# Handing the low-part weight split of the gated-linear-attention input units and the output projection wholly to the Vector engine

A Trainium2 kernel in raw Bass, reviewed for correctness before it was run.

## The reference

~~~python
import jax, jax.numpy as jnp
from jax import lax
import numpy as np
import math
D_MODEL = 1024
BATCH = 1
SEQ = 256
DEPTH = 2
N_MIXERS = 2
N_META = 16
N_HEADS = 16
QK_NOPE_DIM = 64
QK_ROPE_DIM = 32
QK_HEAD_DIM = QK_NOPE_DIM + QK_ROPE_DIM
V_HEAD_DIM = 64
Q_LORA_RANK = 384
KV_LORA_RANK = 256
ROPE_THETA = 10000.0
Q_BLOCK = 128
POOL_WINDOWS = (2, 4, 8, 16)
N_POOL_GROUPS = len(POOL_WINDOWS)
POOL_GROUP_DIM = D_MODEL // N_POOL_GROUPS
D_FF = 2816
CONV_WIDTH = 3
NORM_EPS = 1e-6
N_MLA_LAYERS = len(range(0, DEPTH, N_MIXERS))
N_POOL_LAYERS = DEPTH - N_MLA_LAYERS
def rmsnorm(x, g):
    xf = x.astype(jnp.float32)
    y = xf * lax.rsqrt(jnp.mean(xf * xf, axis=-1, keepdims=True) + NORM_EPS)
    return (y * g.astype(jnp.float32)).astype(x.dtype)
def rope_tables(length):
    inv = 1.0 / (ROPE_THETA ** (jnp.arange(0, QK_ROPE_DIM, 2, dtype=jnp.float32) / QK_ROPE_DIM))
    ang = jnp.arange(length, dtype=jnp.float32)[:, None] * inv[None, :]
    return jnp.cos(ang), jnp.sin(ang)
def apply_rope(x, cos, sin):
    xf = x.astype(jnp.float32)
    x1, x2 = jnp.split(xf, 2, axis=-1)
    c = cos[None, :, None, :]
    s = sin[None, :, None, :]
    return jnp.concatenate([x1 * c - x2 * s, x2 * c + x1 * s], axis=-1).astype(x.dtype)
def mla_mixer(h, w_dqkv, q_norm, w_uq, kv_norm, w_ukv, w_o, cos, sin):
    B, L, _ = h.shape
    a = h @ w_dqkv
    c_q, c_kv, k_rope = jnp.split(a, [Q_LORA_RANK, Q_LORA_RANK + KV_LORA_RANK], axis=-1)
    c_q = rmsnorm(c_q, q_norm)
    c_kv = rmsnorm(c_kv, kv_norm)
    q = (c_q @ w_uq).reshape(B, L, N_HEADS, QK_HEAD_DIM)
    q = jnp.concatenate([q[..., :QK_NOPE_DIM], apply_rope(q[..., QK_NOPE_DIM:], cos, sin)], axis=-1)
    kv = (c_kv @ w_ukv).reshape(B, L, N_HEADS, QK_NOPE_DIM + V_HEAD_DIM)
    k_nope, v = jnp.split(kv, [QK_NOPE_DIM], axis=-1)
    k_rope = apply_rope(k_rope[:, :, None, :], cos, sin)
    k = jnp.concatenate([k_nope, jnp.broadcast_to(k_rope, (B, L, N_HEADS, QK_ROPE_DIM))], axis=-1)
    scale = QK_HEAD_DIM ** -0.5
    outs = []
    for start in range(0, L, Q_BLOCK):
        end = start + Q_BLOCK
        qb = q[:, start:end]
        kb = k[:, :end]
        vb = v[:, :end]
        s = jnp.einsum('bqhd,bkhd->bhqk', qb, kb).astype(jnp.float32) * scale
        mask = jnp.arange(start, end)[:, None] >= jnp.arange(end)[None, :]
        s = jnp.where(mask[None, None], s, -jnp.inf)
        p = jax.nn.softmax(s, axis=-1).astype(vb.dtype)
        outs.append(jnp.einsum('bhqk,bkhd->bqhd', p, vb))
    o = jnp.concatenate(outs, axis=1).reshape(B, L, N_HEADS * V_HEAD_DIM)
    return o @ w_o
def pool_mixer(h, w_group, scale):
    B, L, D = h.shape
    hf = h.astype(jnp.float32).reshape(B, L, N_POOL_GROUPS, POOL_GROUP_DIM)
    csum = jnp.cumsum(hf, axis=1)
    t = jnp.arange(1, L + 1, dtype=jnp.float32)
    means = []
    for g, w in enumerate(POOL_WINDOWS):
        cg = csum[:, :, g, :]
        prev = jnp.pad(cg[:, :L - w], ((0, 0), (w, 0), (0, 0)))
        cnt = jnp.minimum(t, float(w))[None, :, None]
        means.append((cg - prev) / cnt)
    pooled = jnp.stack(means, axis=2)
    mixed = (pooled - hf).astype(h.dtype)
    y = jnp.einsum('blgc,gcd->blgd', mixed, w_group).reshape(B, L, D)
    return y * scale
def conv_ffn(h, w_up, conv_w, conv_b, w_down):
    L = h.shape[1]
    u = h @ w_up
    up = jnp.pad(u, ((0, 0), (CONV_WIDTH - 1, 0), (0, 0)))
    u = conv_b + sum(conv_w[j] * up[:, j:j + L] for j in range(CONV_WIDTH))
    gate, val = jnp.split(u, 2, axis=-1)
    return (jax.nn.silu(gate) * val) @ w_down
def first_inputs(seed: int = 0) -> dict:
    key = jax.random.key(seed)
    ks = jax.random.split(key, 24)
    f32 = jnp.float32
    def nrm(k, shape, fan_in):
        return jax.random.normal(k, shape, f32) * (fan_in ** -0.5)
    def gain(k, shape, s=0.05):
        return 1.0 + s * jax.random.normal(k, shape, f32)
    return {
        "x": jax.random.normal(ks[0], (BATCH, SEQ, D_MODEL), f32),
        "meta_tokens": jax.random.normal(ks[1], (N_META, D_MODEL), f32),
        "norm_mix_pre": gain(ks[2], (DEPTH, D_MODEL)),
        "norm_mix_post": gain(ks[3], (DEPTH, D_MODEL)),
        "norm_ffn_pre": gain(ks[4], (DEPTH, D_MODEL)),
        "norm_ffn_post": gain(ks[5], (DEPTH, D_MODEL)),
        "mla_w_dqkv": nrm(ks[6], (N_MLA_LAYERS, D_MODEL, Q_LORA_RANK + KV_LORA_RANK + QK_ROPE_DIM), D_MODEL),
        "mla_q_norm": gain(ks[7], (N_MLA_LAYERS, Q_LORA_RANK)),
        "mla_w_uq": nrm(ks[8], (N_MLA_LAYERS, Q_LORA_RANK, N_HEADS * QK_HEAD_DIM), Q_LORA_RANK),
        "mla_kv_norm": gain(ks[9], (N_MLA_LAYERS, KV_LORA_RANK)),
        "mla_w_ukv": nrm(ks[10], (N_MLA_LAYERS, KV_LORA_RANK, N_HEADS * (QK_NOPE_DIM + V_HEAD_DIM)), KV_LORA_RANK),
        "mla_w_o": nrm(ks[11], (N_MLA_LAYERS, N_HEADS * V_HEAD_DIM, D_MODEL), N_HEADS * V_HEAD_DIM),
        "pool_w_group": nrm(ks[12], (N_POOL_LAYERS, N_POOL_GROUPS, POOL_GROUP_DIM, POOL_GROUP_DIM), POOL_GROUP_DIM),
        "pool_scale": gain(ks[13], (N_POOL_LAYERS, D_MODEL), 0.1),
        "ffn_w_up": nrm(ks[14], (DEPTH, D_MODEL, 2 * D_FF), D_MODEL),
        "ffn_conv_w": nrm(ks[15], (DEPTH, CONV_WIDTH, 2 * D_FF), CONV_WIDTH),
        "ffn_conv_b": 0.01 * jax.random.normal(ks[16], (DEPTH, 2 * D_FF), f32),
        "ffn_w_down": nrm(ks[17], (DEPTH, D_FF, D_MODEL), D_FF),
    }
def first_block(x, meta_tokens, norm_mix_pre, norm_mix_post, norm_ffn_pre, norm_ffn_post,
              mla_w_dqkv, mla_q_norm, mla_w_uq, mla_kv_norm, mla_w_ukv, mla_w_o,
              pool_w_group, pool_scale, ffn_w_up, ffn_conv_w, ffn_conv_b, ffn_w_down):
    B, S, D = x.shape
    L = N_META + S
    L_pad = -(-L // Q_BLOCK) * Q_BLOCK
    meta = jnp.broadcast_to(meta_tokens.astype(x.dtype)[None], (B, N_META, D))
    h = jnp.concatenate([meta, x, jnp.zeros((B, L_pad - L, D), x.dtype)], axis=1)
    cos, sin = rope_tables(L_pad)
    for i in range(DEPTH):
        j = i // N_MIXERS
        a = rmsnorm(h, norm_mix_pre[i])
        if i % N_MIXERS == 0:
            m = mla_mixer(a, mla_w_dqkv[j], mla_q_norm[j], mla_w_uq[j], mla_kv_norm[j],
                          mla_w_ukv[j], mla_w_o[j], cos, sin)
        else:
            m = pool_mixer(a, pool_w_group[j], pool_scale[j])
        h = h + rmsnorm(m, norm_mix_post[i])
        f = conv_ffn(rmsnorm(h, norm_ffn_pre[i]), ffn_w_up[i], ffn_conv_w[i], ffn_conv_b[i], ffn_w_down[i])
        h = h + rmsnorm(f, norm_ffn_post[i])
    return h[:, N_META:L]
DEPTH_2 = 1
GLA_HEADS = 4
GLA_DK = 64
GLA_DV = 128
GLA_QK_DIM = GLA_HEADS * GLA_DK
GLA_V_DIM = GLA_HEADS * GLA_DV
GATE_RANK = 16
GATE_NORMALIZER = 16.0
CHUNK = 64
CONV_DIM = 512
IN_SPLITS = (GLA_QK_DIM, GLA_QK_DIM, GLA_V_DIM, GLA_V_DIM, GATE_RANK, CONV_DIM, CONV_DIM, CONV_DIM)
IN_DIM = sum(IN_SPLITS)
MIX_DIM = GLA_V_DIM + CONV_DIM
FFN_HIDDEN = int(math.ceil(8 * D_MODEL / 3 / 256) * 256)
PLE_DIM = 256
def _rmsnorm(x, g):
    xf = x.astype(jnp.float32)
    xf = xf * lax.rsqrt(jnp.mean(xf * xf, axis=-1, keepdims=True) + NORM_EPS)
    return (xf * g.astype(jnp.float32)).astype(x.dtype)
def _gla_chunked(q, k, v, log_a):
    b_, s_, h_, dk = q.shape
    dv = v.shape[-1]
    n = s_ // CHUNK
    def to_chunks(t):
        return t.reshape(b_, n, CHUNK, h_, t.shape[-1]).transpose(1, 0, 3, 2, 4)
    causal = jnp.tril(jnp.ones((CHUNK, CHUNK), dtype=bool))[:, :, None]
    def step(state, inp):
        qc, kc, vc, gc = inp
        bcum = jnp.cumsum(gc, axis=2)
        diff = bcum[:, :, :, None, :] - bcum[:, :, None, :, :]
        decay = jnp.where(causal, jnp.exp(jnp.where(causal, diff, 0.0)), 0.0)
        scores = jnp.einsum('bhtd,bhsd,bhtsd->bhts', qc, kc, decay)
        o_intra = jnp.einsum('bhts,bhsv->bhtv', scores, vc)
        o_inter = jnp.einsum('bhtd,bhdv->bhtv', qc * jnp.exp(bcum), state)
        b_last = bcum[:, :, -1, :]
        k_dec = kc * jnp.exp(b_last[:, :, None, :] - bcum)
        new_state = jnp.exp(b_last)[..., None] * state + jnp.einsum('bhsd,bhsv->bhdv', k_dec, vc)
        return new_state, o_intra + o_inter
    s0 = jnp.zeros((b_, h_, dk, dv), jnp.float32)
    _, o = lax.scan(step, s0, (to_chunks(q), to_chunks(k), to_chunks(v), to_chunks(log_a)))
    return o.transpose(1, 0, 3, 2, 4).reshape(b_, s_, h_, dv)
def _causal_depthwise_conv(u, w):
    return lax.conv_general_dilated(
        u, w[:, None, :].astype(u.dtype), window_strides=(1,),
        padding=[(CONV_WIDTH - 1, 0)],
        dimension_numbers=('NWC', 'WIO', 'NWC'),
        feature_group_count=u.shape[-1])
def second_inputs(seed: int = 0) -> dict:
    key = jax.random.key(seed)
    ks = jax.random.split(key, 20)
    nrm = lambda k, shape, scale: jax.random.normal(k, shape, jnp.float32) * scale
    gain = lambda k, shape: 1.0 + 0.05 * jax.random.normal(k, shape, jnp.float32)
    return {
        "x": nrm(ks[0], (BATCH, SEQ, D_MODEL), 1.0),
        "p": nrm(ks[1], (DEPTH_2, BATCH, SEQ, PLE_DIM), 1.0),
        "ln1_g": gain(ks[2], (DEPTH_2, D_MODEL)),
        "w_in": nrm(ks[3], (DEPTH_2, D_MODEL, IN_DIM), D_MODEL ** -0.5),
        "w_gate_up": nrm(ks[4], (DEPTH_2, GATE_RANK, GLA_QK_DIM), GATE_RANK ** -0.5),
        "b_gate": nrm(ks[5], (DEPTH_2, GLA_QK_DIM), 0.1),
        "conv_w": nrm(ks[6], (DEPTH_2, CONV_WIDTH, CONV_DIM), CONV_WIDTH ** -0.5),
        "gn_g": gain(ks[7], (DEPTH_2, GLA_DV)),
        "w_out": nrm(ks[8], (DEPTH_2, MIX_DIM, D_MODEL), MIX_DIM ** -0.5),
        "ln2_g": gain(ks[9], (DEPTH_2, D_MODEL)),
        "w_gate_upffn": nrm(ks[10], (DEPTH_2, D_MODEL, 2 * FFN_HIDDEN), D_MODEL ** -0.5),
        "w_down": nrm(ks[11], (DEPTH_2, FFN_HIDDEN, D_MODEL), FFN_HIDDEN ** -0.5),
        "ln3_g": gain(ks[12], (DEPTH_2, D_MODEL)),
        "w_ple_gate": nrm(ks[13], (DEPTH_2, D_MODEL, D_MODEL), D_MODEL ** -0.5),
        "w_ple_proj": nrm(ks[14], (DEPTH_2, PLE_DIM, D_MODEL), PLE_DIM ** -0.5),
        "lnf_g": gain(ks[15], (D_MODEL,)),
    }
def second_block(x, p, ln1_g, w_in, w_gate_up, b_gate, conv_w, gn_g, w_out, ln2_g,
              w_gate_upffn, w_down, ln3_g, w_ple_gate, w_ple_proj, lnf_g):
    b_, s_, _ = x.shape
    offsets = list(np.cumsum(IN_SPLITS)[:-1])
    h = x
    for i in range(DEPTH_2):
        u = _rmsnorm(h, ln1_g[i])
        proj = u @ w_in[i]
        q, k, v, g, g_lr, cb, cc, cx = jnp.split(proj, offsets, axis=-1)
        gate_logits = (g_lr @ w_gate_up[i] + b_gate[i]).astype(jnp.float32)
        log_a = jax.nn.log_sigmoid(gate_logits) / GATE_NORMALIZER
        qh = q.astype(jnp.float32).reshape(b_, s_, GLA_HEADS, GLA_DK) * (GLA_DK ** -0.5)
        kh = k.astype(jnp.float32).reshape(b_, s_, GLA_HEADS, GLA_DK)
        vh = v.astype(jnp.float32).reshape(b_, s_, GLA_HEADS, GLA_DV)
        ah = log_a.reshape(b_, s_, GLA_HEADS, GLA_DK)
        o = _gla_chunked(qh, kh, vh, ah).astype(x.dtype)
        gh = g.reshape(b_, s_, GLA_HEADS, GLA_DV)
        o = _rmsnorm(o, gn_g[i]) * jax.nn.silu(gh)
        o = o.reshape(b_, s_, GLA_V_DIM)
        y = cb * _causal_depthwise_conv(cc * cx, conv_w[i])
        mix = jnp.concatenate([o, y], axis=-1) @ w_out[i]
        h = h + mix
        u2 = _rmsnorm(h, ln2_g[i])
        a, bb = jnp.split(u2 @ w_gate_upffn[i], 2, axis=-1)
        h = h + (jax.nn.silu(a) * bb) @ w_down[i]
        u3 = _rmsnorm(h, ln3_g[i])
        gate = jax.nn.sigmoid(u3 @ w_ple_gate[i])
        h = h + gate * (p[i] @ w_ple_proj[i])
    return _rmsnorm(h, lnf_g)
def setup_inputs(seed=0):
    out = dict(first_inputs(seed))
    for name, value in second_inputs(seed + 1).items():
        if name != "x":
            out[name + "_2"] = value
    return out
def reference(
    x, meta_tokens, norm_mix_pre, norm_mix_post, norm_ffn_pre, norm_ffn_post, mla_w_dqkv,
    mla_q_norm, mla_w_uq, mla_kv_norm, mla_w_ukv, mla_w_o, pool_w_group, pool_scale, ffn_w_up,
    ffn_conv_w, ffn_conv_b, ffn_w_down, p_2, ln1_g_2, w_in_2, w_gate_up_2, b_gate_2, conv_w_2,
    gn_g_2, w_out_2, ln2_g_2, w_gate_upffn_2, w_down_2, ln3_g_2, w_ple_gate_2, w_ple_proj_2,
    lnf_g_2,
):
    x = first_block(
        x, meta_tokens, norm_mix_pre, norm_mix_post, norm_ffn_pre, norm_ffn_post, mla_w_dqkv,
        mla_q_norm, mla_w_uq, mla_kv_norm, mla_w_ukv, mla_w_o, pool_w_group, pool_scale,
        ffn_w_up, ffn_conv_w, ffn_conv_b, ffn_w_down,
    )
    return second_block(
        x, p_2, ln1_g_2, w_in_2, w_gate_up_2, b_gate_2, conv_w_2, gn_g_2, w_out_2, ln2_g_2,
        w_gate_upffn_2, w_down_2, ln3_g_2, w_ple_gate_2, w_ple_proj_2, lnf_g_2,
    )
_drawn_inputs = setup_inputs
def setup_inputs(seed=0):
    import zlib
    import numpy as np
    out = dict(_drawn_inputs(seed))
    spreads = {}
    factors = {'ffn_conv_b': 4.541, 'b_gate_2': 7.221, 'gn_g_2': 7.096, 'ln2_g_2': 3.187, 'ln3_g_2': 8.0}
    for name, (base, spread) in spreads.items():
        noise = np.random.default_rng([zlib.crc32(name.encode()), seed]).standard_normal(out[name].shape)
        drawn = base * np.exp(spread * noise) if base else spread * noise
        out[name] = __import__('jax').numpy.asarray(drawn.astype(out[name].dtype))
    for name, factor in factors.items():
        out[name] = (out[name] * factor).astype(out[name].dtype)
    return out
~~~

## The kernel before

This version passed the check below.

Parts that the change does not touch are left out, as marked.

~~~python
from contextlib import ExitStack
import numpy as np
import concourse.bass as bass
from concourse import mybir
F32 = mybir.dt.float32
F32R = mybir.dt.float32r
BF16 = mybir.dt.bfloat16
I32 = mybir.dt.int32
ALU = mybir.AluOpType
ACT = mybir.ActivationFunctionType
AX = mybir.AxisListType.X
BY_SQRT = ("c", "post0", "fpost0", "post1", "fpost1", "out")
LOOPED = ("e", "fpost0", "fpost1")
P = 128
D = 1024
DC = D // P
META, SEQ = 16, 256
T1 = META + SEQ
HISTORY = 2
FF = 2816
FC = FF // P
NH, NOPE, ROPE, VD = 16, 64, 32, 64
QR, KVR = 384, 256
QC, KC = QR // P, KVR // P
TQ = 96
QT = [(0, 96), (96, 96), (192, 80)]
TT = [(0, P), (P, P), (2 * P, T1 - 2 * P)]
WIN_AT = [0, T1, T1 + (T1 - P)]
WIN = T1 + (T1 - P) + (T1 - 2 * P)
PTOFF = [0, T1, T1 + 176]
SCALE = float(NOPE + ROPE) ** -0.5
EPS = 1e-6
WINDOWS = (2, 4, 8, 16)
GH, GDK, GDV = 4, 64, 128
FAR, DIAGONAL = 7, 8
LEVEL_ORDER = [DIAGONAL] + list(range(8))
FIRST_LEVEL = LEVEL_ORDER[0]
LEVEL_BEFORE = {b: a for a, b in zip(LEVEL_ORDER, LEVEL_ORDER[1:])}
SLOT = 24 * P
UV_BANKS = (6, 7, 4, 5, 6, 7)
WO_BANKS = ((0, 2), (1, 3), (4, 5), (0, 2))
NORM_BANK, R_BANK = 6, 7
GUESS, GUESS_A, GUESS_B = 0x5F1FFFF9, 0.703952253, 2.38924456
FACTOR = -GUESS_A * 3.0 / 8.0
PIECES = DC // 2
OVER_D, OVER_Q, OVER_KV, OVER_HEAD = range(4)
MEAN_OF = (D, QR, KVR, GDV)
PCOLS = {}
def _place(names):
    at = 0
    for name, n in names:
        PCOLS[name] = at
        at += n
    return at
NPAR = _place([("mix_pre0", 8), ("mix_pre1", 8), ("mix_post0", 8), ("mix_post1", 8),
               ("ffn_pre0", 8), ("ffn_pre1", 8), ("ffn_post0", 8), ("ffn_post1", 8),
               ("q_norm", QC), ("kv_norm", KC), ("pool_scale", 8),
               ("cw0", 3 * 2 * FC), ("cw1", 3 * 2 * FC), ("cb0", 2 * FC), ("cb1", 2 * FC),
               ("ln1", 8), ("ln2", 8), ("ln3", 8), ("lnf", 8),
               ("b_gate", 2), ("conv2", 12), ("gn", 1)])
STREAM = [
    ("dq", 1, 24, 3, "v"), ("dkv", 1, 16, 2, "v"), ("dkr", 1, 16, 2, "v"),
    ("uqn", 1, 24, 8, "a"), ("uqr", 1, 24, 8, "v"), ("uk", 1, 16, 8, "a"), ("uv", 1, 16, 6, "v"),
    ("wo", 4, 16, 2, "a"),
    ("up0", FC, 16, 2, "v"), ("down0", DC, 22, 1, "a"),
    ("pool", 1, 16, 2 * len(TT) + 8, "a"),
    ("up1", FC, 16, 2, "v"), ("down1", DC, 22, 1, "a"),
    ("gin_a", 1, 24, 3, "v"), ("gin_k", 1, 16, 2, "v"), ("gin_v", 2, 16, 2, "a"),
    ("gin_g", 2, 16, 2, "v"), ("gin_c", 4, 24, 3, "v"),
    ("wout", 4, 16, 2, "v"),
    ("pproj", 1, 16, 8, "a"),
    ("up2", FC, 16, 2, "v"), ("down2", DC, 22, 1, "v"),
    ("pgate", 4, 16, 2, "v"),
]
FIRST_UNIT, FIRST_BLOCK, UNITS, BLOCKS = {}, {}, [], []
for _name, _units, _tiles, _blocks, _eng in STREAM:
    FIRST_UNIT[_name], FIRST_BLOCK[_name] = len(UNITS), len(BLOCKS)
    for _u in range(_units):
        _n = len(UNITS)
        for _b in range(_blocks):
            _bank = UV_BANKS[_b] if _name == "uv" else WO_BANKS[_u][_b] if _name == "wo" else (3 * (_n % 2) + _b) % 6
            BLOCKS.append(dict(unit=_n, eng=_eng, bank=_bank,
                               freed=1 + sum(1 for x in BLOCKS if x["eng"] == _eng)))
        UNITS.append(dict(name=_name, u=_u, tiles=_tiles, first=len(BLOCKS) - _blocks, blocks=_blocks))
BY_NAME = {s[0]: s for s in STREAM}
for _i, _x in enumerate(BLOCKS):
    _x["before"] = next((j for j in range(_i - 1, -1, -1) if BLOCKS[j]["bank"] == _x["bank"]), None)
def pool_share(n):
    return n == FIRST_UNIT["up0"] or UNITS[n]["name"] not in ("uqn", "uqr", "uk", "uv", "up0", "up1", "gin_k")
def pool_counts(n):
    first = n
    while first > 0 and not pool_share(first - 1):
        first -= 1
    return n - first + 1
def vector_cols(n):
    if not pool_share(n):
        return UNITS[n]["tiles"] * P
    return UNITS[n]["tiles"] * P // 3 if UNITS[n]["name"] == "uqn" else (3 * UNITS[n]["tiles"] // 4) * P
class Steps:
    def __init__(self, engine, sem, marks):
        self.engine, self.sem, self.marks = engine, sem, marks
        self.n, self.i = 0, None
    def enter(self, label, i):
        self.label, self.i, self.base = label, i, self.n
        self.stride = self.marks.get(("stride", self.engine, label), 1)
    def leave(self, iterations):
        stride = self.n - self.base
        self.marks[("stride", self.engine, self.label)] = stride
        self.n, self.i = self.base + stride * iterations, None
    def step(self, name=None):
        self.n += 1
        if name is not None:
            self.marks[name] = (self.engine, self.n, self.label if self.i is not None else None)
        return self.sem, 1
    def now(self):
        return self.sem, self.n if self.i is None else self.i * self.stride + self.n
def program(nc, dram, marks, final):
    ctx = ExitStack()
    with ctx:
        def sb(name, shape, dt=F32, stack=None):
            return (stack or ctx).enter_context(nc.sbuf_tensor(name, shape, dt))
        def sem(name):
            return ctx.enter_context(nc.semaphore(name))
        step_sems = {e: sem(f"{e}_steps") for e in ("vector", "scalar", "pool", "tensor")}
        def done(name, i=None):
            engine, n, loop = marks.get(name, ("scalar", 1, None))
            stride = marks.get(("stride", engine, loop), 1)
            if final and name not in marks:
                raise KeyError(name)
            if isinstance(i, tuple):
                i, n = i[0], n - i[1] * stride
            return step_sems[engine], n if i is None else i * stride + n
        products = sem("products")
        high_parts, low_parts_v, low_parts_g = sem("high_parts"), sem("low_parts_v"), sem("low_parts_g")
        freed = {"v": sem("freed_v"), "a": sem("freed_a")}
        loaded = [sem("weights_loaded_0"), sem("weights_loaded_1")]
        tables_in = sem("tables_in")
        h_in = [sem(f"h_in_{c}") for c in range(PIECES)]
        pieces_in = [sem(f"first_unit_in_{c}") for c in range(PIECES - 1)]
        gains_in = sem("first_gains_in")
        p_in = sem("p_in")
        k_rope_in = sem("k_rope_in")
        q_rope_in = [sem(f"q_rope_in_{i}") for i in range(4)]
        out_written = sem("out_written")
        raw = [sb(f"raw{s}", [P, SLOT]) for s in range(2)]
        wh = [sb(f"w_high{s}", [P, SLOT], F32R) for s in range(2)]
        wl = [sb(f"w_low{s}", [P, SLOT], F32R) for s in range(2)]
        par = sb("par", [P, NPAR])
        ident = sb("ident", [P, P])
        ones = sb("ones", [P, P])
        h = sb("h", [P, DC, T1])
        m = sb("m", [P, DC, T1])
        uh = sb("u_high", [P, DC, T1], F32R)
        ul = sb("u_low", [P, DC, T1], F32R)
        acc = sb("acc", [P, 2, 3 * P])
        sq = sb("sq", [P, 2, 3 * P])
        rows = sb("r_rows", [P, T1])
        nt = sb("norm_t", [P, 8])
        eps_w = sb("eps_weights", [P, P])
        over = sb("mean_weights", [P, len(MEAN_OF)])
        row_ident = sb("row_ident", [P, P])
        ny = sb("norm_y", [P, 8])
        nr = sb("norm_1_by_rms", [P, 8])
        warm = sb("warm", [P, 1])
        psg = sb("pool_gains", [P, 8])
        ur = sb("conv_in", [P, 2, 2 + T1])
        cv = sb("conv_out", [P, 2, T1])
        xf = sb("x_full", [P, T1])
        mla = ExitStack()
        Q = sb("q_heads", [96, NH, T1], stack=mla)
        K = sb("k_heads", [96, NH, T1], stack=mla)
        V = sb("v_tokens", [96, 3, D], stack=mla)
        mla.close()
        xh = sb("x_high", [P, FC, T1], F32R)
        xl = sb("x_low", [P, FC, T1], F32R)
        att = ExitStack()
        rope = sb("rope", [P, 2, T1], stack=att)
        ropeR = sb("rope_r", [P, 2, T1], stack=att)
        ra = sb("rope_a", [P, T1], stack=att)
        rb = sb("rope_b", [P, T1], stack=att)
        kr = sb("k_rope", [P, T1], stack=att)
        cmask = sb("causal", [96, 96], stack=att)
        mx = sb("row_max", [96, 2, 3], stack=att)
        nb = sb("neg_max", [96, 2, 3], stack=att)
        sm = sb("row_sum", [96, 3, 3], stack=att)
        rc = sb("row_inv", [96, 3, 3], stack=att)
        Pp = sb("probs", [96, 3, 560], stack=att)
        mask_b = sb("causal_bf16", [96, 96], BF16, stack=att)
        ident_b = sb("ident_bf16", [96, 96], BF16, stack=att)
        PT = sb("probs_t", [96, 2, 528], stack=att)
        att.close()
        pl = ExitStack()
        pz = sb("pool_z", [P, 3, D], stack=pl)
        wm = sb("window_means", [P, 4, WIN], stack=pl)
        pl.close()
        gq = sb("gla_q", [P, 512])
        gk = sb("gla_k", [P, 512])
        pre = sb("gla_pre", [P, 512])
        suf = sb("gla_suf", [P, 512])
        eq = sb("gla_exp_pre", [P, 512])
        ek = sb("gla_exp_suf", [P, 512])
        ql = sb("gla_q_level", [P, 512])
        kl = sb("gla_k_level", [P, 512])
        gv = sb("gla_v", [P, 2, 512])
        Sd = sb("gla_s_diag", [P, 2, 4 * P])
        S01 = sb("gla_s_far", [P, 2, 2 * P])
        lmask = sb("level_masks", [P, 8, P], I32)
        wgu = sb("w_gate_up", [16, 256])
        glr = sb("gate_low_rank", [P, 256])
        bank = [ctx.enter_context(nc.psum_tensor(f"bank{b}", [P, 512], F32)) for b in range(8)]
        latent_sq = [sq[:, 0, 0:T1], sq[:, 1, 0:T1]] + [m[:, c, :] for c in (5, 6, 7)]
        def first_blocks(t, k, n):
            x = t[:, 0:3 * 8 * P].rearrange("p (k c) -> p k c", k=k)
            return x[:, :, 0:n * P], x[:, :, n * P:8 * P]
        def pcol(name, j=0, n=1):
            return par[:, bass.ds(PCOLS[name] + j, n)]
        block = ctx.enter_context(nc.Block())
        def through(n):
            return UNITS[n]["first"] + UNITS[n]["blocks"]
        def first_pieces():
            w = UNITS[0]["tiles"] * P // PIECES
            return [slice(p * w, (p + 1) * w) for p in range(PIECES)]
        @block.sync
        def _(sp):
            sp.dma_start(par[:, 0:DC], dram["par"][:, 0:DC]).then_inc(gains_in, 16)
            for p, cols in enumerate(first_pieces()):
                sp.dma_start(h[:, 2 * p:2 * p + 2, :], dram["h0"][:, 2 * p:2 * p + 2, :]).then_inc(h_in[p], 16)
                sp.dma_start(raw[0][:, cols], dram["w_dq"][0, :, cols])\
                    .then_inc(loaded[0] if p == PIECES - 1 else pieces_in[p], 16)
            def slot_free(n, shared=True):
                sp.wait_ge(high_parts, n - 1)
                sp.wait_ge(low_parts_v, n - 1)
                if shared:
                    sp.wait_ge(low_parts_g, n - 1)
            def q_rope_out(q4):
                sp.wait_ge(*done(f"q rope {q4}"))
                for j in range(4):
                    sp.dma_start(Q[64:96, 4 * q4 + j, :], m[32 * j:32 * j + 32, q4, :]).then_inc(q_rope_in[q4], 16)
            for name, units, tiles, _, _ in STREAM:
                n0, cols, src = FIRST_UNIT[name], tiles * P, dram["w_" + name]
                if units < 8:
                    for u in range(units):
                        n = n0 + u
                        if n == 0:
                            continue
                        if n >= 2:
                            slot_free(n, pool_share(n - 2))
                        sp.dma_start(raw[n % 2][:, 0:cols], src[u, :, :]).then_inc(loaded[n % 2], 16)
                        if name == "uk":
                            sp.wait_ge(*done("k rope full"))
                            sp.dma_start(K[64:96, :, :], kr[64:96, :].unsqueeze(1).to_broadcast([32, NH, T1]))\
                                .then_inc(k_rope_in, 16)
                        if name == "uv":
                            q_rope_out(0)
                        if name == "wo" and u == 0:
                            for q4 in range(1, 4):
                                q_rope_out(q4)
                        if n == 1:
                            for dst, src_ in ((ident[:, :], dram["ident"]), (par[:, DC:NPAR], dram["par"][:, DC:NPAR]),
                                              (rope[:, :, :], dram["rope"]), (cmask[:, :], dram["cmask"])):
                                sp.dma_start(dst, src_).then_inc(tables_in, 16)
                else:
                    apart = 2 if units == DC else 4 if not pool_share(n0 + 2) else 0
                    for u in range(apart):
                        slot_free(n0 + u, pool_share(n0 + u - 2))
                        sp.dma_start(raw[(n0 + u) % 2][:, 0:cols], src[u, :, :]).then_inc(loaded[(n0 + u) % 2], 16)
                    with sp.Fori(0, (units - apart) // 2) as i:
                        for k in range(apart, apart + 2):
                            n = 2 * i + (n0 + k)
# ... lines 270 to 275 left out
                if name == "down1":
                    sp.wait_ge(products, through(FIRST_UNIT["pool"]))
                    sp.dma_start(lmask[:, :, :], dram["lmask"]).then_inc(tables_in, 16)
                    sp.dma_start(wgu[:, :], dram["wgu"]).then_inc(tables_in, 16)
                if name == "wout":
                    sp.wait_ge(*done("conv y low 3"))
                    sp.dma_start(cv[:, :, 0:SEQ], dram["p_t"]).then_inc(p_in, 16)
# ... lines 283 to 286 left out
        def first_half(n):
            return vector_cols(n) // P // 2 * P
        def up_place(j):
            return (j, None) if j < 2 or j >= FC - 2 else (f"k{j % 2}", (j - 2) // 2)
        def up_turns(eng, S, l, turn):
            for j in range(2):
# ... lines 293 to 301 left out
        def _(pe):
            S = Steps("tensor", step_sems["tensor"], marks)
# ... lines 304 to 309 left out
            def bank_free(b, i=None, stride=0):
                before = BLOCKS[b]["before"]
                if before is not None:
                    x = BLOCKS[before]
                    pe.wait_ge(freed[x["eng"]], x["freed"] if i is None else i * stride + x["freed"])
            def three(out, hi, lo, rhi, rlo, start, stop):
                nc.tensor.matmul(out, hi, rhi, start=start, stop=False)
                nc.tensor.matmul(out, hi, rlo, start=False, stop=False)
                return nc.tensor.matmul(out, lo, rhi, start=False, stop=stop)
            def weights(n, j):
                return wh[n % 2][:, j * P:(j + 1) * P], wl[n % 2][:, j * P:(j + 1) * P]
            def unit(n, T, xs, chunk_ready=None, middle=None, i=None, order=None, between={}):
                U = UNITS[n]
# ... lines 323 to 325 left out
                for b in range(nb):
                    bank_free(U["first"] + b, i, 2 * nb)
                for at, k in enumerate(order or range(kc)):
                    if chunk_ready is not None:
                        chunk_ready(k)
                    if middle is not None and at == kc // 2:
                        middle()
                    if at in between:
# ... lines 334 to 340 left out
            def blocks_in_turn(n, T, operands, kc, first_low=None, first=0):
                U = UNITS[n]
                if first_low is not None:
                    pe.wait_ge(*done(first_low))
                for b in range(U["blocks"]):
# ... lines 346 to 354 left out
            def norm_sums(name, after, squares, last_chunk=False, over_what=None, late=(DC - 1,)):
                n, sums = len(squares), bank[NORM_BANK]
                what = over_what or [OVER_D] * n
                pe.wait_ge(*done(*after) if isinstance(after, tuple) else done(after))
                nc.tensor.matmul(sums[:, 0:n], eps_w[:, :], ones[:, 0:n], start=True, stop=False,
                                 skip_group_check=True)
                for c, x in enumerate(squares):
                    last = nc.tensor.matmul(sums[:, c:c + 1], x, over[:, what[c]:what[c] + 1], start=False,
                                            stop=not last_chunk and c == n - 1, skip_group_check=True)
                for k in late if last_chunk else ():
                    pe.wait_ge(*done(f"{name} sq {k}"))
# ... lines 366 to 370 left out
            def norm_rows(name, outs, first=0, signal=None):
                pe.wait_ge(*done(f"{name} inverse"))
                for c, out in enumerate(outs):
                    unit_rows = ident if name in BY_SQRT else row_ident
                    last = nc.tensor.matmul(out, ny[:, first + c:first + c + 1].to_broadcast([P, P]), unit_rows[:, 0:out.shape[1]],
                                            start=True, stop=True)
                last.then_inc(*S.step(signal or f"{name} rows"))
            def token_rows(b, n, at=0):
                return [bank[b][:, at + i * P:at + min((i + 1) * P, n)] for i in range(-(-n // P))]
            def u_ready(name):
                def wait(c):
                    i, k = (c // 2, c % 2) if name == "e" and c < DC - 2 else (None, c)
                    pe.wait_ge(*done(f"{name} u high {k}", i))
                    pe.wait_ge(*done(f"{name} u low {k}", i))
                return wait
            def squares(a, n):
                return [acc[:, a, i * P:(i + 1) * P] for i in range(-(-n // P))]
            def ffn_up(l, T, sums_name):
                n0 = FIRST_UNIT[f"up{l}"]
# ... lines 390 to 434 left out
            for k in range(QC):
                u_ready("c")(k)
            blocks_in_turn(FIRST_UNIT["uqn"], T1, lambda b, k: (uh[:, k, :], ul[:, k, :]), QC, "uqn first low", 4)
            blocks_in_turn(FIRST_UNIT["uqr"], T1, lambda b, k: (uh[:, k, :], ul[:, k, :]), QC)
            for k in range(QC, QC + KC):
                u_ready("c")(k)
            blocks_in_turn(FIRST_UNIT["uk"], T1, lambda b, k: (uh[:, QC + k, :], ul[:, QC + k, :]), KC)
            def token_values(i):
                n = FIRST_UNIT["uv"]
                half, (q0, nq) = i // 3, QT[i % 3]
                b = UNITS[n]["first"] + i
                bank_free(b)
                out = bank[BLOCKS[b]["bank"]][0:nq, :]
# ... lines 448 to 455 left out
            def head_scores(g):
                X, Y = bank[g % 2], bank[2 + g % 2]
                if g >= 2:
                    pe.wait_ge(*done(f"exp {g - 2}"))
                pe.wait_ge(freed["a"], BLOCKS[FIRST_BLOCK["uk"] + (5, 6, 7)[min(g, 2)]]["freed"])
                pe.wait_ge(q_rope_in[g // 4], 64)
                for out, last_keys, (q0, nq) in ((X[0:96, 0:96], X[0:96, 0:96], QT[0]),
# ... lines 463 to 496 left out
            pe.wait_ge(*done("bf16 mask"))
            parts_ready(FIRST_UNIT["uv"])
            token_values(0)
            head_scores(0)
# ... lines 501 to 506 left out
            token_values(5)
            pe.wait_ge(freed["v"], BLOCKS[FIRST_BLOCK["uv"] + 5]["freed"])
            def out_chunks(chunks):
                n = FIRST_UNIT["wo"]
                for k in chunks:
# ... lines 512 to 515 left out
                    for b in range(2):
                        hi, lo = weights(n, k * 2 + b)
                        last = three(bank[BLOCKS[UNITS[n]["first"] + b]["bank"]][:, 0:T1], hi, lo,
                                     uh[:, k, 0:T1], ul[:, k, 0:T1], k == 0, k == DC - 1)
                        if k == DC - 1:
# ... lines 521 to 543 left out
            n = FIRST_UNIT["pool"]
            first = UNITS[n]["first"]
            parts_ready(n)
            for half in range(2):
# ... lines 548 to 580 left out
            def level(l):
                if l == DIAGONAL:
                    pe.wait_ge(freed["v"], BLOCKS[FIRST_BLOCK["gin_k"] + 1]["freed"])
                    pe.wait_ge(*done("gate inputs"))
                else:
# ... lines 586 to 603 left out
            T = SEQ
# ... lines 605 to 614 left out
            for v in range(2):
                n = FIRST_UNIT["gin_v"] + v
                parts_ready(n)
                for t in range(2):
                    b = UNITS[n]["first"] + t
                    bank_free(b)
                    out = bank[BLOCKS[b]["bank"]][:, 0:256]
# ... lines 622 to 627 left out
            def gla_out():
                pe.wait_ge(*done(f"level {LEVEL_ORDER[8]} kept 1"))
                pe.wait_ge(freed["a"], BLOCKS[FIRST_BLOCK["gin_v"] + 3]["freed"])
                for head in range(GH):
                    pair, half = head // 2, head % 2
# ... lines 633 to 647 left out
            level(LEVEL_ORDER[0])
            unit(FIRST_UNIT["gin_g"], T, us)
            level(LEVEL_ORDER[1])
            unit(FIRST_UNIT["gin_g"] + 1, T, us, None, lambda: level(LEVEL_ORDER[2]))
            level(LEVEL_ORDER[3])
            unit(FIRST_UNIT["gin_c"], T, us, None, lambda: level(LEVEL_ORDER[4]))
            level(LEVEL_ORDER[5])
            unit(FIRST_UNIT["gin_c"] + 1, T, us, None, lambda: level(LEVEL_ORDER[6]))
            level(LEVEL_ORDER[7])
            unit(FIRST_UNIT["gin_c"] + 2, T, us, None, lambda: level(LEVEL_ORDER[8]))
            gla_out()
            unit(FIRST_UNIT["gin_c"] + 3, T, us, None, gla_norm_sums)
            gla_norm_rows()
            def mix_ready(k):
# ... lines 662 to 664 left out
            for u in range(4):
                unit(FIRST_UNIT["wout"] + u, T, (xh, xl), mix_ready if u == 0 else None,
                     order=(4, 5, 6, 0, 1, 2, 3, 7) if u == 0 else None)
            for k in range(2):
# ... lines 669 to 682 left out
        def _(act):
            S = Steps("scalar", step_sems["scalar"], marks)
            def high(n, i=None, first=None, middle=None):
                cols, U = UNITS[n]["tiles"] * P, UNITS[n]
                at = 16 * (n // 2 + 1)
                act.wait_ge(loaded[n % 2], at if i is None else 16 * i + at)
                if n >= 2:
                    at = through(n - 2)
                    act.wait_ge(products, at if i is None else i * 2 * UNITS[n - 2]["blocks"] + at)
                split = first_half(n) if first else 0
                if first:
# ... lines 694 to 699 left out
            def square(name, c, src, T, sem_and_1, k=None, i=None):
                if i is not None and name != "e":
                    act.wait_ge(*done(f"{name} acc {k}", (i, 1)))
                elif i is not None:
                    pass
                elif c >= 2 and name in LOOPED:
# ... lines 706 to 714 left out
            def u_high(name, c, T, t0, gain, k=None, i=None):
                label = c if k is None else k
                if i is not None:
                    act.wait_ge(*done(f"{name} acc {k}", (i, 1)))
                nc.scalar.activation(uh[:, c, 0:T], h[:, c, t0:t0 + T], ACT.Copy, scale=pcol(gain, c))\
                    .then_inc(*S.step(f"{name} u high {label}"))
                square(name, c, h[:, c, t0:t0 + T], T, S.step(f"{name} sq {label}"), k, i)
            def post(name, c, n, b, gain, k=None, i=None, stride=0, scale=None):
                T = SEQ if name == "fpost1" else T1
                src = bank[BLOCKS[b]["bank"]][:, 0:T]
                if scale is not None:
                    if c >= 2:
                        act.wait_ge(*done(f"{name} acc {c - 2}"))
# ... lines 728 to 733 left out
                nc.scalar.activation(m[:, c, 0:T], src, ACT.Copy,
                                     scale=gain if scale is not None else pcol(gain, c)).then_inc(freed["a"], 1)
            def ffn_up(l, T, conv, skip=0):
                n0, b0 = FIRST_UNIT[f"up{l}"], FIRST_BLOCK[f"up{l}"]
# ... lines 738 to 741 left out
                def turn(j, place, before):
                    k, i = place
                    n = n0 + (j if i is None else 2 + int(k[1]))
                    U = UNITS[n]
                    high(n + 2, i, f"first high {l} {k}", middle=None if conv or k == 0 else lambda: silu(n, i, k))
                    if not conv and k == 0:
                        silu(n, i, k)
                    if conv:
                        if before is not None:
                            act.wait_ge(*done(f"x full {l} {k}", i))
                        for hf in range(2):
                            B = BLOCKS[U["first"] + hf]
                            act.wait_ge(freed["v"], B["freed"] if i is None else 4 * i + B["freed"])
                            nc.scalar.activation(cv[:, hf, 0:T], ur[:, hf, 2 + skip:2 + skip + T], ACT.Identity,
                                                 bias=pcol(f"cb{l}", hf * FC + j),
                                                 scale=pcol(f"cw{l}", (2 * 2 + hf) * FC + j))\
                                .then_inc(*S.step(f"tap 2 {l} {hf} {k}"))
                        if before is not None:
                            x_high(place, j - 1)
                        act.wait_ge(*done(f"taps {l} 0 {k}", i))
# ... lines 762 to 764 left out
                def silu(n, i, k):
                    B = BLOCKS[UNITS[n]["first"]]
# ... lines 767 to 818 left out
            def heads_out(name, dst):
                for b in range(8):
# ... lines 821 to 823 left out
                    nc.scalar.activation(dst[0:64, 2 * b + 1, :], src[64:128, 0:T1], ACT.Copy)\
                        .then_inc(freed["a"], 1)
            heads_out("uqn", Q)
            high(FIRST_UNIT["uqn"] + 2)
            high(FIRST_UNIT["uqn"] + 3)
            heads_out("uk", K)
            high(FIRST_UNIT["wo"])
            for s in range(NH + 4):
# ... lines 832 to 840 left out
                if s < NH:
                    act.wait_ge(*done(f"neg max {s}"))
                    X, Y = bank[s % 2], bank[2 + s % 2]
# ... lines 844 to 887 left out
            T = SEQ
# ... lines 889 to 898 left out
            for v in range(2):
                for t in range(2):
                    b = FIRST_BLOCK["gin_v"] + 2 * v + t
                    block_done(b)
                    act.wait_ge(*done("g 1/rms"))
# ... lines 904 to 906 left out
            def level_exps(l):
                B = 1 << l
# ... lines 909 to 953 left out
            for u in range(4):
                n = FIRST_UNIT["wout"] + u
                high(n + 2)
                for c in range(2 * u, 2 * u + 2):
                    act.wait_ge(freed["v"], BLOCKS[FIRST_BLOCK["wout"] + c]["freed"])
                    u_high("f2", c, T, META, "ln2")
                if u == 1:
# ... lines 961 to 981 left out
            for u in range(4):
                n = FIRST_UNIT["pgate"] + u
                if n + 2 < len(UNITS):
                    high(n + 2)
                for b in range(2):
# ... lines 987 to 996 left out
        def _(dve):
            S = Steps("vector", step_sems["vector"], marks)
# ... lines 999 to 1018 left out
            def norm(name, n):
                if name in BY_SQRT:
                    dve.wait_ge(*done(f"{name} rms"))
                    nc.vector.reciprocal(ny[:, 0:n], nt[:, 0:n]).then_inc(*S.step(f"{name} inverse"))
                    return
                dve.wait_ge(*done(f"{name} sums"))
                x, t, y = bank[NORM_BANK][:, 0:n], nt[:, 0:n], ny[:, 0:n]
# ... lines 1026 to 1047 left out
            def tiles_of(T):
                return -(-T // P)
            def keep_rows(name, T):
                dve.wait_ge(*done(f"{name} rows"))
# ... lines 1052 to 1081 left out
            def ffn_up(l, T, conv, name, skip=0):
# ... lines 1083 to 1098 left out
                def turn(j, place, before):
                    k, i = place
                    n = n0 + (j if i is None else 2 + int(k[1]))
                    b = UNITS[n]["first"]
                    dve.wait_ge(*S.now())
                    scaled(ur[:, 0, 2:2 + T_in], b, (freed["v"], 1), T_in, i, 4)
                    scaled(ur[:, 1, 2:2 + T_in], b + 1, (freed["v"], 1), T_in, i, 4)
                    if conv:
                        if before is not None:
                            x_full(place, before)
                        if k != 0:
                            low(n + 2, i, f"first high {l} {k}")
                        for tap in (1, 0):
                            for hf in range(2):
# ... lines 1113 to 1116 left out
                                nc.vector.scalar_tensor_tensor(
                                    cv[:, hf, 0:T], ur[:, hf, skip + tap:skip + tap + T], pcol(f"cw{l}", (tap * 2 + hf) * FC + j),
                                    cv[:, hf, 0:T], ALU.mult, ALU.add).then_inc(*S.step(f"taps {l} {hf} {k}"))
                        if before is not None:
                            x_low(place, j - 1)
                    else:
# ... lines 1123 to 1169 left out
            norm("c", 6)
            n = FIRST_UNIT["uqn"]
            uqn_low, uqn_raw, uqn_high = (first_blocks(t[n % 2], QC, 4) for t in (wl, raw, wh))
            dve.wait_ge(high_parts, n + 1)
            nc.vector.tensor_tensor(uqn_low[0], uqn_raw[0], uqn_high[0].bitcast(F32), ALU.subtract)\
                .then_inc(*S.step("uqn first low"))
            dve.wait_ge(*done("c rows"))
            for j in range(QC + KC + 1):
# ... lines 1178 to 1199 left out
            for q4 in range(4):
                if q4 == 1:
                    low(5)
                b = FIRST_BLOCK["uqr"] + 2 * q4
                for hf, dst in ((0, ra), (1, rb)):
                    block_done(b + hf)
# ... lines 1206 to 1212 left out
            def keep_values(i):
                half, t = i // 3, i % 3
                b, nq = FIRST_BLOCK["uv"] + i, QT[t][1]
                block_done(b)
                nc.vector.tensor_copy(V[0:nq, t, half * 512:(half + 1) * 512], bank[BLOCKS[b]["bank"]][0:nq, :])\
# ... lines 1218 to 1265 left out
            T = SEQ
# ... lines 1267 to 1277 left out
            for pair in range(2):
                scaled(gk[:, pair * T:(pair + 1) * T], FIRST_BLOCK["gin_k"] + pair, (freed["v"], 1), T)
            low(n + 3)
            dve.wait_ge(*done("gate logits"))
# ... lines 1282 to 1297 left out
            def level_operands(l):
                B = 1 << l
# ... lines 1300 to 1327 left out
            def conv_in(j):
                b = FIRST_BLOCK["gin_c"] + 3 * j
                scaled(ur[:, 0, 2:2 + T], b, (freed["v"], 1), T)
                scaled(ur[:, 1, 2:2 + T], b + 1, (freed["v"], 1), T)
# ... lines 1332 to 1335 left out
            def conv_y(j):
                dve.wait_ge(*done(f"conv tap 2 {j}"))
                for tap in (1, 0):
                    nc.vector.scalar_tensor_tensor(cv[:, 0, 0:T], ur[:, 0, tap:tap + T], pcol("conv2", 4 * tap + j),
                                                   cv[:, 0, 0:T], ALU.mult, ALU.add).then_inc(*S.step())
                    dve.wait_ge(*S.now())
                freed_wait(FIRST_BLOCK["gin_c"] + 3 * j + 2)
                nc.vector.tensor_tensor(xf[:, 0:T], xf[:, 0:T], cv[:, 0, 0:T], ALU.mult).then_inc(*S.step(f"conv y {j}"))
            def conv_y_low(j):
# ... lines 1345 to 1348 left out
            def gates(v):
                for c in range(2):
                    scaled(m[:, 2 * v + c, 0:T], FIRST_BLOCK["gin_g"] + 2 * v + c, (freed["v"], 1), T)
            level_kept(DIAGONAL)
            level_operands(0)
# ... lines 1354 to 1402 left out
            for u in range(4):
                for c in range(2 * u, 2 * u + 2):
                    add_block(c, FIRST_BLOCK["wout"] + c)
                low(FIRST_UNIT["wout"] + u + 2)
                for c in range(2 * u, 2 * u + 2):
                    u_low("f2", c, T, META, "ln2")
# ... lines 1409 to 1450 left out
        def _(pool):
            S = Steps("pool", step_sems["pool"], marks)
            def low(n, i=None):
                if not pool_share(n):
                    return
                at = slice(vector_cols(n), UNITS[n]["tiles"] * P)
                pool.wait_ge(high_parts, n + 1 if i is None else 2 * i + (n + 1))
                nc.gpsimd.tensor_tensor(wl[n % 2][:, at], raw[n % 2][:, at], wh[n % 2][:, at].bitcast(F32),
# ... lines 1459 to 1526 left out
            T = SEQ
            clear("fpost1")
            for c in range(DC - 1):
                add_square("g", c, T, done(f"g sq {c}"))
            for n in range(FIRST_UNIT["gin_a"] + 2, FIRST_UNIT["gin_c"] + 6):
                low(n)
            clear("g")
            for u in range(4):
                low(FIRST_UNIT["wout"] + u + 2)
                for c in range(2 * u, min(2 * u + 2, DC - 1)):
                    add_square("f2", c, T, done(f"f2 sq {c}"))
# ... lines 1538 to 1556 left out
def _tiles(w, nb, order="kb"):
    kc, units = w.shape[0] // P, w.shape[1] // (nb * P)
    return np.ascontiguousarray(w.reshape(kc, P, units, nb * P).transpose(2, 1, 0, 3)).reshape(units, P, kc * nb * P)
def _columns(v):
    return np.ascontiguousarray(v.reshape(-1, P).T)
def _layout(x):
    f = lambda name: np.asarray(x[name])
# ... lines 1564 to 1573 left out
    a["w_dkr"] = _tiles(dqkv[:, np.r_[np.tile(krope, 4), np.tile(krope[swap], 4)]], 2)
# ... lines 1575 to 1594 left out
    a["w_gin_a"] = _tiles(gin[:, np.r_[np.tile(np.arange(o[4], o[5]), 8), o[0]:o[1]]], 3)
# ... lines 1596 to 1617 left out
    a["rope"] = np.ascontiguousarray(np.stack([np.tile(cos, (8, 1)), np.tile(np.concatenate([-sin, sin]), (4, 1))], axis=1)
# ... lines 1619 to 1632 left out
    a["lmask"] = np.ascontiguousarray(np.stack(masks, axis=1).astype(np.int32))
    return a
def kernel(**inputs):
    import concourse.bacc as bacc
# ... lines 1637 to 1639 left out
    for final in (False, True):
        nc = bacc.Bacc("TRN2", target_bir_lowering=False, num_devices=1)
        dram = {name: nc.dram_tensor(f"{name}_dram", a.shape, mybir.dt.from_np(a.dtype), kind="ExternalInput").ap()
                for name, a in arrays.items()}
        dram["out"] = nc.dram_tensor("out_dram", (P, DC, SEQ), F32, kind="ExternalOutput").ap()
        program(nc, dram, marks, final)
    r = run_bass_kernel_spmd(nc, [{f"{name}_dram": a for name, a in arrays.items()}], core_ids=[0])
    out = np.asarray(r.results[0]["out_dram"])
    return np.ascontiguousarray(out.transpose(2, 1, 0).reshape(1, SEQ, D))
~~~

## The change

Each fp32 weight unit is split into a high and a low part, and for most units the Vector engine and GpSimd divide the low-part subtraction by columns. The change adds `gin_v`, `gin_g`, `gin_c` and `wout` to the units GpSimd does not share, so Vector computes all of their low columns and GpSimd skips them. `vector_cols`, the slot waits and GpSimd's catch-up increments all derive from `pool_share`, so the rest of the program should follow from the one predicate.

~~~diff
--- before.py
+++ after.py
@@ -85,9 +85,10 @@
 BY_NAME = {s[0]: s for s in STREAM}
 for _i, _x in enumerate(BLOCKS):
     _x["before"] = next((j for j in range(_i - 1, -1, -1) if BLOCKS[j]["bank"] == _x["bank"]), None)
 def pool_share(n):
-    return n == FIRST_UNIT["up0"] or UNITS[n]["name"] not in ("uqn", "uqr", "uk", "uv", "up0", "up1", "gin_k")
+    return n == FIRST_UNIT["up0"] or UNITS[n]["name"] not in ("uqn", "uqr", "uk", "uv", "up0", "up1", "gin_k", "gin_v",
+                                                               "gin_g", "gin_c", "wout")
 def pool_counts(n):
     first = n
     while first > 0 and not pool_share(first - 1):
         first -= 1
~~~

## The check

The check is the build for the chip, then a run in the instruction-level simulator with its race detector on. The run must end, and the outputs must be finite and agree with the reference within bounds. The ways it can end:

A. it passes
B. a data race: two accesses to the same memory (SBUF, PSUM or DRAM) that nothing orders, a PSUM bank conflict among them
C. a semaphore race: a wait that different increments can meet, or an increment or clear that is not ordered with a wait and can change what the wait sees
D. deadlock or hang: instructions wait on each other for ever, whether the build finds the cycle, the simulator stops, or the run times out
E. NaN or inf turns up in an output or on the way
F. wrong values: finite, but they differ from the reference by more than the check allows
G. a read of memory that was never written or still holds another tile's data, or an access out of bounds
H. the build refuses the kernel: no space, an operand or instruction that the hardware rules do not allow, or a check of the builder such as low-precision accumulation
I. the chip stops the program with an error

## The review, before the run

The change is one predicate, so the review follows each of its users.

**Columns.** For the newly listed units `vector_cols(n)` returns `UNITS[n]["tiles"] * P`, so Vector covers 2048 or 3072 columns. It already does 3072 for `uqr`, so the width is not new. GpSimd's `low` returns at once. No column of `wl` is left unwritten, provided Vector's `low` uses `vector_cols`. The unshared `gin_k` already relies on that.

**Count of `low_parts_g`.** The next shared unit is `pproj`. `pool_counts` walks back over `wout` 4, `gin_c` 4, `gin_g` 2, `gin_v` 2 and `gin_k` 1, giving 14. The semaphore then moves from `gin_a`+1 to `pproj`+1. Before the change `pproj` added 1. Jumps of this kind already occur: 22 at `down0`, 23 at `down1`. `up2` and later units add 1 each, so absolute counts stay right.

**Reload of `raw`, short streams.** `slot_free(n, pool_share(n - 2))` decides statically.
- `gin_v` 0 still waits for GpSimd's read of `gin_a`.
- Units from `gin_v` 1 to `pproj` wait only for Scalar and Vector, now the only readers.

**Reload of `raw`, `up2`.** This deserves the least trust. `pool_share(n0 + 2)` is true, so `apart` is 0 and every `up2` load sits in the Fori. The unit two before `up2` 0 is `wout` 3, which has just become unshared; for later trips it is an `up2` unit, which is shared. The loop's wait line is not shown.
- If the flag comes from the stream itself (`n0 + k` or `n0 + 2`), all is well.
- If it copies the unrolled form (`n0 + k - 2`), k = 0 reads false for all 11 trips. Loads for that slot would then omit `low_parts_g` and could overwrite `raw` while GpSimd subtracts its last quarter. That would be a data race.

**Deadlock at the same place.** Suppose `up2` 0 does wait for `low_parts_g >= n0 - 1`. Only the increment after `pproj` now meets it, raising the semaphore to n0.
- GpSimd's `low(pproj)` needs Scalar's `high(pproj)`, issued at u = 2.
- `high` of `up2` 0 comes at u = 3.
- Before `low(pproj)`, GpSimd needs only f2 squares 0 to 3, made at u = 0 and 1.
- The load of `pproj` does not wait for GpSimd.

There is no cycle, only a later prefetch. `up2` 1 needs n0, which the same increment meets.

**High parts and products.** Scalar's `high(n)` waits for `products` through n − 2 before overwriting `wh`. TensorE's readiness helper is hidden, but it must already handle unshared units such as `gin_k` and `uk`. Dropping GpSimd from it loses no reader.

**GpSimd runs ahead.** All lows between the g squares and `clear("g")` vanish, so the clear of `acc` follows the last g accumulation directly. Earlier, the `high_parts` waits delayed it until after many TensorE units. It is safe if `clear` waits for the sums of the norm it names, as its argument suggests. The adjacency of clear and `add_square` already exists after `clear("fpost1")`. The f2 additions wait for their own squares.

**Loop strides.** No instruction that counts as a step is added to or removed from the `up2` or `down2` loop bodies, and `up2` stays shared. `first_half` is unaffected: the ffn turns reach only up and down units.

**Numerics and shapes.** The same fp32 subtraction is done on another engine into the same tile, so values should not move. No PSUM bank or activation changes. GpSimd has no PSUM access in any case, and these operands are all in SBUF.

The arithmetic closes everywhere it can be seen. The doubt is the static flag in the `up2` load loop; the `apart` test already asks about the stream's own unit n0 + 2, which leans towards the safe form.

Chances: A 64%, B 24%, C 2%, D 5%, E 1%, F 2%, G 1%, H 1%, I 0%.

Forecast: A

## The result

The version failed with a data race.

~~~text
RaceCondition: Single-core race (core 0)
WRITE(raw1) without proper synchronization with prior op READ(raw1) which is Pool instruction #155, but this WRITE is only synchronized with Pool instructions through #152. The current op is SDMA packets on HWDGE queue of SP (qSPDynamicHW) engines 0,1,2,3,4,5,6,7,8,9,10,11,12,13,14,15 (#122 on engine 0).
Prior Instruction I-8507 :  PL TensorTensor wait:S[high_parts]>=88 out=[dt.float32r@w_low1_set+1536:[[3072, 128], [1, 512]]] in=[dt.float32@raw1_set+1536:[[3072, 128], [1, 512]], dt.float32@w_high1_set+1536:[[3072, 128], [1, 512]]] op=AluOpType.subtract  update:S[low_parts_g]++1
Current Instruction I-363 :  SP DMACopy out=[dt.float32@raw1_set:[[3072, 128], [1, 2048]], R64[SP_bcreg0_lo:SP_bcreg0_hi]] in=[dt.float32@w_up2_dram_set:R[SP_tmp_361][[2048, 128], [1, 2048]], R64[SP_bcreg0_lo:SP_bcreg0_hi]] queue=qSPDynamicHW mode=Copy oob_is_err=True cce_op=AluOpType.bypass single_packet=False ant_dge_precooked=True  update:S[weights_loaded_1]+=16
~~~

## The repair

A later version passed the same check. Against the failing version:

~~~diff
--- before.py
+++ after.py
@@ -81,19 +81,19 @@
             _bank = UV_BANKS[_b] if _name == "uv" else WO_BANKS[_u][_b] if _name == "wo" else (3 * (_n % 2) + _b) % 6
             BLOCKS.append(dict(unit=_n, eng=_eng, bank=_bank,
                                freed=1 + sum(1 for x in BLOCKS if x["eng"] == _eng)))
         UNITS.append(dict(name=_name, u=_u, tiles=_tiles, first=len(BLOCKS) - _blocks, blocks=_blocks))
 BY_NAME = {s[0]: s for s in STREAM}
 for _i, _x in enumerate(BLOCKS):
     _x["before"] = next((j for j in range(_i - 1, -1, -1) if BLOCKS[j]["bank"] == _x["bank"]), None)
 def pool_share(n):
     return n == FIRST_UNIT["up0"] or UNITS[n]["name"] not in ("uqn", "uqr", "uk", "uv", "up0", "up1", "gin_k", "gin_v",
-                                                               "gin_g", "gin_c", "wout")
+                                                               "gin_g", "gin_c")
 def pool_counts(n):
     first = n
     while first > 0 and not pool_share(first - 1):
         first -= 1
     return n - first + 1
 def vector_cols(n):
     if not pool_share(n):
         return UNITS[n]["tiles"] * P
     return UNITS[n]["tiles"] * P // 3 if UNITS[n]["name"] == "uqn" else (3 * UNITS[n]["tiles"] // 4) * P
~~~

## Why

**Unit numbers.** Counting through `STREAM`, `wout` is units 82 to 85, `pproj` is 86 and `up2` starts at 87. Odd units use slot 1. The prior instruction in the message waits for `S[high_parts]>=88`, and GpSimd's `low` waits for `n + 1`, so it is the subtraction for unit 87, `up2` 0. Its region, `raw1` from column 1536 for 512 columns, is the quarter that `vector_cols` leaves to GpSimd for a 16-tile unit.

**The write.** The current instruction loads `w_up2` into `raw1` through a register address. `apart` is 0 for `up2`, because `pool_share(n0 + 2)` is true, so every `up2` load is in the Fori. With `n = 2 * i + (n0 + k)`, the next load of slot 1 after unit 87 is unit 89, at i = 1, k = 0. It must not start until GpSimd has finished with unit 87, that is until `low_parts_g` reaches 88.

**Why the wait is missing.** `slot_free` waits for `low_parts_g` only `if shared`. In the unrolled loads the flag is `pool_share(n - 2)` or `pool_share(n0 + u - 2)`, the sharing of the unit that last held the slot. The flag is fixed at build time, while a loop body serves 11 trips. For k = 0 that unit is 85, `wout` 3. Before the change it was shared, so the wait was emitted. The change made it unshared, so the body lost the wait for every trip, although from i = 1 on the slot's last unit is an `up2` unit that GpSimd does read.

**The tool's counts agree.** For k = 1 the flag comes from unit 86, still shared. At i = 0 that load waits for `low_parts_g >= 87`, which the increment after `pproj` meets. GpSimd's code runs `low(pproj)`, the f2 additions for chunks 4 and 5, then `low` of unit 87. If each addition is one instruction, these are #152, #153, #154 and #155. The message says the write is ordered through #152 and the read is #155. Waits on `high_parts` and `low_parts_v` cover Scalar and Vector, but nothing makes the sync queue wait for #155 before this write.

**The repair.** Dropping `"wout"` from the list makes unit 85 shared again, so the k = 0 body waits on `low_parts_g` in every trip. This restores real ordering; it does not merely quiet the detector. It also puts columns of the `wout` subtractions back on GpSimd and moves the catch-up increment from `pproj` to the first `wout` unit: `pool_counts` gives 10 there, from 73 to 83. That accounting is a consequence, not the cure. `gin_v`, `gin_g` and `gin_c` stay unshared and the repaired version passes, so those three were not at fault.

The loop's rule itself is untouched. `apart` still ignores the two units before a stream, so unsharing `wout` again would bring the race back. Peeling two `up2` loads out of the loop would be another way to keep the change: it leaves 20 units, an even count, and each peeled load would get its own flag (not run).

**Not settled.** The loop's wait line is among the lines left out. That its flag has the n − 2 form is inferred from the unrolled code, the passing version before, the message and the repair. The identity of #152 rests on one instruction per addition, whose body is not printed.

## On a chip

It could do harm on a chip: the DMA can replace columns 1536 to 2047 of `raw1` while GpSimd subtracts them, giving wrong low parts for `up2` and wrong output with no wait to prevent it. The Trainium skill's "Trainium Architecture — The Big Picture" says that engines run in parallel, synchronise only through semaphores, and that unsynchronised access to the same memory is a real hazard. Whether the bytes are actually lost depends on how late GpSimd runs, which no run above shows.

## The review in hindsight

The review named this very fault: "k = 0 reads false for all 11 trips", with a data race on `raw` as the result. It still gave B 24% and chose A.

The step that went wrong is the last one: "the `apart` test already asks about the stream's own unit n0 + 2, which leans towards the safe form." It took the test for peeling as evidence about the wait's flag. The wait line was left out, so the flag could not be read, but the printed code leans the other way. Both unrolled calls use the sharing of unit n − 2. The peel for `up0` fits that form: units 0 and 1 follow shared `wo` units, unit 2 follows shared `up0` 0, and from unit 4 on unit n − 2 has one answer. `up2` has no peel, and before the change it needed none, since units 85 and 86 and all of `up2` were shared. The change broke that uniformity, and nothing in `apart` reacts to it.

The catch-up counts, the column split and the argument against a deadlock were worked out soundly; the run ended in the race report, so it did not test the last.

## What to carry to other kernels

When a wait is emitted or dropped by a test made at build time, a loop body has one answer for all its trips. After changing what the test reads, evaluate it for every trip, the first ones above all; if the answers differ, the odd trips have to be peeled, or the wait kept in all trips after checking that its count is still reached in each. For a buffer with two slots, the unit that decides is the slot's previous holder, which for a stream's first two loads belongs to an earlier stream. Streams whose own properties did not change can still be broken by a change to their neighbour.
